# Mean-square matmuls placed inside half-token chunks at the layer boundaries, with an extra discarded matmul after each

A Trainium2 kernel in raw Bass, reviewed for correctness before it was run.

## The reference

~~~python
import jax, jax.numpy as jnp
from jax import lax
import numpy as np
D_MODEL = 1024
BATCH = 1
SEQ = 512
DEPTH = 2
N_EVEN = (DEPTH + 1) // 2
N_ODD = DEPTH // 2
HEAD_DIM = 64
D_CONV_A = D_MODEL // 2
N_FOX_HEADS = (D_MODEL // 2) // HEAD_DIM
D_FOX = N_FOX_HEADS * HEAD_DIM
SHORT_CONV_WIDTH = 3
CONFORMER_CONV_WIDTH = 31
BLOCK_Q = 128
_FF_RAW = -(-8 * D_MODEL // 3)
D_FF = -(-_FF_RAW // 256) * 256
RMS_EPS = 1e-6
LN_EPS = 1e-5
OFF_GB = 0
OFF_GC = OFF_GB + D_CONV_A
OFF_XA = OFF_GC + D_CONV_A
OFF_Q = OFF_XA + D_CONV_A
OFF_K = OFF_Q + D_FOX
OFF_V = OFF_K + D_FOX
OFF_F = OFF_V + D_FOX
D_IN_EVEN = OFF_F + N_FOX_HEADS
def rms_norm(x, g):
    xf = x.astype(jnp.float32)
    y = xf * lax.rsqrt(jnp.mean(xf * xf, axis=-1, keepdims=True) + RMS_EPS)
    return (y * g.astype(jnp.float32)).astype(x.dtype)
def layer_norm(x, g, b):
    xf = x.astype(jnp.float32)
    mu = jnp.mean(xf, axis=-1, keepdims=True)
    xc = xf - mu
    var = jnp.mean(xc * xc, axis=-1, keepdims=True)
    y = xc * lax.rsqrt(var + LN_EPS)
    return (y * g.astype(jnp.float32) + b.astype(jnp.float32)).astype(x.dtype)
def causal_depthwise_conv(x, w):
    k_width, ch = w.shape
    return lax.conv_general_dilated(
        x, w[:, None, :].astype(x.dtype), window_strides=(1,),
        padding=[(k_width - 1, 0)], dimension_numbers=("NWC", "WIO", "NWC"),
        feature_group_count=ch)
def forgetting_attention(q, k, v, log_f):
    seq = q.shape[1]
    c = jnp.cumsum(log_f, axis=1).transpose(0, 2, 1)
    scale = HEAD_DIM ** -0.5
    outs = []
    for start in range(0, seq, BLOCK_Q):
        end = start + BLOCK_Q
        s = jnp.einsum("bqhd,bkhd->bhqk", q[:, start:end], k[:, :end],
                       preferred_element_type=jnp.float32) * scale
        bias = c[:, :, start:end, None] - c[:, :, None, :end]
        mask = (start + jnp.arange(BLOCK_Q))[:, None] >= jnp.arange(end)[None, :]
        s = jnp.where(mask, s + bias, -jnp.inf)
        p = jax.nn.softmax(s, axis=-1)
        outs.append(jnp.einsum("bhqk,bkhd->bqhd", p.astype(v.dtype), v[:, :end]))
    return jnp.concatenate(outs, axis=1)
def shortconv_fox_mixer(h, w_in, b_f, conv_w, w_out):
    bsz, seq, _ = h.shape
    proj = h @ w_in
    gate_b = proj[..., OFF_GB:OFF_GC]
    gate_c = proj[..., OFF_GC:OFF_XA]
    xa = proj[..., OFF_XA:OFF_Q]
    y_a = gate_b * causal_depthwise_conv(gate_c * xa, conv_w)
    q = proj[..., OFF_Q:OFF_K].reshape(bsz, seq, N_FOX_HEADS, HEAD_DIM)
    k = proj[..., OFF_K:OFF_V].reshape(bsz, seq, N_FOX_HEADS, HEAD_DIM)
    v = proj[..., OFF_V:OFF_F].reshape(bsz, seq, N_FOX_HEADS, HEAD_DIM)
    log_f = jax.nn.log_sigmoid((proj[..., OFF_F:] + b_f).astype(jnp.float32))
    y_b = forgetting_attention(q, k, v, log_f).reshape(bsz, seq, D_FOX)
    return jnp.concatenate([y_a, y_b.astype(h.dtype)], axis=-1) @ w_out
def conformer_conv_module(h, w_pw1, b_pw1, w_dw, b_dw, ln_g, ln_b, w_pw2, b_pw2):
    a, g = jnp.split(h @ w_pw1 + b_pw1, 2, axis=-1)
    u = a * jax.nn.sigmoid(g)
    u = causal_depthwise_conv(u, w_dw) + b_dw
    u = jax.nn.silu(layer_norm(u, ln_g, ln_b))
    return u @ w_pw2 + b_pw2
def swiglu_ffn(h, w_ffn_in, w_ffn_out):
    g, u = jnp.split(h @ w_ffn_in, 2, axis=-1)
    return (jax.nn.silu(g) * u) @ w_ffn_out
def first_inputs(seed: int = 0) -> dict:
    key = jax.random.key(seed)
    ks = jax.random.split(key, 20)
    f32 = jnp.float32
    nrm = lambda k, shape, s: (jax.random.normal(k, shape, f32) * s)
    gain = lambda k, shape: 1.0 + 0.05 * jax.random.normal(k, shape, f32)
    return {
        "x": jax.random.normal(ks[0], (BATCH, SEQ, D_MODEL), f32),
        "norm_mix_pre": gain(ks[1], (DEPTH, D_MODEL)),
        "norm_mix_post": gain(ks[2], (DEPTH, D_MODEL)),
        "norm_ffn_pre": gain(ks[3], (DEPTH, D_MODEL)),
        "norm_ffn_post": gain(ks[4], (DEPTH, D_MODEL)),
        "w_in": nrm(ks[5], (N_EVEN, D_MODEL, D_IN_EVEN), D_MODEL ** -0.5),
        "b_forget": 1.0 + 3.0 * jax.random.uniform(ks[6], (N_EVEN, N_FOX_HEADS), f32),
        "w_short_conv": nrm(ks[7], (N_EVEN, SHORT_CONV_WIDTH, D_CONV_A), SHORT_CONV_WIDTH ** -0.5),
        "w_out": nrm(ks[8], (N_EVEN, D_CONV_A + D_FOX, D_MODEL), (D_CONV_A + D_FOX) ** -0.5),
        "w_pw1": nrm(ks[9], (N_ODD, D_MODEL, 2 * D_MODEL), D_MODEL ** -0.5),
        "b_pw1": nrm(ks[10], (N_ODD, 2 * D_MODEL), 0.02),
        "w_dw": nrm(ks[11], (N_ODD, CONFORMER_CONV_WIDTH, D_MODEL), CONFORMER_CONV_WIDTH ** -0.5),
        "b_dw": nrm(ks[12], (N_ODD, D_MODEL), 0.02),
        "ln_g": gain(ks[13], (N_ODD, D_MODEL)),
        "ln_b": nrm(ks[14], (N_ODD, D_MODEL), 0.02),
        "w_pw2": nrm(ks[15], (N_ODD, D_MODEL, D_MODEL), D_MODEL ** -0.5),
        "b_pw2": nrm(ks[16], (N_ODD, D_MODEL), 0.02),
        "w_ffn_in": nrm(ks[17], (DEPTH, D_MODEL, 2 * D_FF), D_MODEL ** -0.5),
        "w_ffn_out": nrm(ks[18], (DEPTH, D_FF, D_MODEL), D_FF ** -0.5),
    }
def first_block(x, norm_mix_pre, norm_mix_post, norm_ffn_pre, norm_ffn_post,
              w_in, b_forget, w_short_conv, w_out,
              w_pw1, b_pw1, w_dw, b_dw, ln_g, ln_b, w_pw2, b_pw2,
              w_ffn_in, w_ffn_out):
    h = x
    for layer in range(DEPTH):
        j = layer // 2
        u = rms_norm(h, norm_mix_pre[layer])
        if layer % 2 == 0:
            m = shortconv_fox_mixer(u, w_in[j], b_forget[j], w_short_conv[j], w_out[j])
        else:
            m = conformer_conv_module(u, w_pw1[j], b_pw1[j], w_dw[j], b_dw[j],
                                      ln_g[j], ln_b[j], w_pw2[j], b_pw2[j])
        h = h + rms_norm(m, norm_mix_post[layer])
        f = swiglu_ffn(rms_norm(h, norm_ffn_pre[layer]), w_ffn_in[layer], w_ffn_out[layer])
        h = h + rms_norm(f, norm_ffn_post[layer])
    return h
N_A_LAYERS = DEPTH // 2
N_B_LAYERS = DEPTH - N_A_LAYERS
HG_EXPAND = 128
HG_HEADS = D_MODEL // HG_EXPAND
HG_DV = D_MODEL // HG_HEADS
HG_CHUNK = 32
ATT_HEAD_DIM = 64
ATT_Q_HEADS = D_MODEL // ATT_HEAD_DIM
ATT_KV_HEADS = 2
ATT_GROUP = ATT_Q_HEADS // ATT_KV_HEADS
WINDOW = 128
D_FF_2 = 2816
CONV_WIDTH = 3
EPS = 1e-6
F32 = jnp.float32
def rms_norm_2(x, g):
    xf = x.astype(F32)
    xf = xf * lax.rsqrt(jnp.mean(xf * xf, axis=-1, keepdims=True) + EPS)
    return (xf * g.astype(F32)).astype(x.dtype)
def alibi_slopes(n_heads):
    return jnp.asarray(2.0 ** (-8.0 * np.arange(1, n_heads + 1) / n_heads), F32)
def hgrn2_chunked(q, k, v, logf):
    b_, s_, h_, dk = q.shape
    dv = v.shape[-1]
    n_chunks = s_ // HG_CHUNK
    def to_chunks(t):
        return t.reshape(b_, n_chunks, HG_CHUNK, h_, t.shape[-1]).transpose(1, 0, 3, 2, 4)
    qc, kc, vc, gc = to_chunks(q), to_chunks(k), to_chunks(v), to_chunks(logf)
    causal = jnp.tril(jnp.ones((HG_CHUNK, HG_CHUNK), bool))[:, :, None]
    def step(state, inp):
        qb, kb, vb, gb = inp
        cum = jnp.cumsum(gb, axis=2)
        o_inter = jnp.einsum('bhtk,bhkv->bhtv', qb * jnp.exp(cum), state)
        rel = cum[:, :, :, None, :] - cum[:, :, None, :, :]
        decay = jnp.exp(jnp.where(causal, rel, -jnp.inf))
        scores = jnp.einsum('bhtk,bhsk,bhtsk->bhts', qb, kb, decay)
        o_intra = jnp.einsum('bhts,bhsv->bhtv', scores, vb)
        last = cum[:, :, -1:, :]
        new_state = (jnp.exp(last[:, :, 0, :])[..., None] * state
                     + jnp.einsum('bhsk,bhsv->bhkv', kb * jnp.exp(last - cum), vb))
        return new_state, o_inter + o_intra
    s0 = jnp.zeros((b_, h_, dk, dv), F32)
    _, o = lax.scan(step, s0, (qc, kc, vc, gc))
    return o.transpose(1, 0, 3, 2, 4).reshape(b_, s_, h_, dv)
def hgrn2_mixer(x, w_in, lower_bound, out_norm, w_out):
    b_, s_, _ = x.shape
    q, f, i, g = jnp.split(x @ w_in, 4, axis=-1)
    q = jax.nn.silu(q.astype(F32)) * HG_EXPAND ** -0.5
    forget = lower_bound + (1.0 - lower_bound) * jax.nn.sigmoid(f.astype(F32))
    logf = jnp.log(forget)
    k = 1.0 - forget
    heads = lambda t: t.reshape(b_, s_, HG_HEADS, -1)
    o = hgrn2_chunked(heads(q), heads(k), heads(i.astype(F32)), heads(logf))
    o = rms_norm_2(o, out_norm) * jax.nn.silu(heads(g.astype(F32)))
    return o.reshape(b_, s_, D_MODEL).astype(x.dtype) @ w_out
def shared_kv(h, kv_norm, w_kv):
    b_, s_, _ = h.shape
    k, v = jnp.split(rms_norm_2(h, kv_norm) @ w_kv, 2, axis=-1)
    return (k.reshape(b_, s_, ATT_KV_HEADS, ATT_HEAD_DIM),
            v.reshape(b_, s_, ATT_KV_HEADS, ATT_HEAD_DIM))
def swa_sink_attention(x, k, v, w_q, sinks, w_o):
    b_, s_, _ = x.shape
    nb = s_ // WINDOW
    q = (x @ w_q).reshape(b_, nb, WINDOW, ATT_KV_HEADS, ATT_GROUP, ATT_HEAD_DIM)
    def band(t):
        tb = t.reshape(b_, nb, WINDOW, ATT_KV_HEADS, ATT_HEAD_DIM)
        prev = jnp.pad(tb[:, :-1], ((0, 0), (1, 0), (0, 0), (0, 0), (0, 0)))
        return jnp.concatenate([prev, tb], axis=2)
    kb, vb = band(k), band(v)
    scores = jnp.einsum('bnqkgd,bnskd->bnkgqs', q.astype(F32), kb.astype(F32)) * ATT_HEAD_DIM ** -0.5
    q_idx = jnp.arange(WINDOW)[:, None] + WINDOW
    k_idx = jnp.arange(2 * WINDOW)[None, :]
    dist = q_idx - k_idx
    key_abs = (jnp.arange(nb) * WINDOW)[:, None] + jnp.arange(2 * WINDOW)[None, :] - WINDOW
    valid = ((dist >= 0) & (dist < WINDOW))[None] & (key_abs >= 0)[:, None, :]
    slopes = alibi_slopes(ATT_Q_HEADS).reshape(ATT_KV_HEADS, ATT_GROUP)
    scores = scores - slopes[:, :, None, None] * dist.astype(F32)
    scores = jnp.where(valid[None, :, None, None], scores, -jnp.inf)
    sink = sinks.astype(F32).reshape(ATT_KV_HEADS, ATT_GROUP)[None, None, :, :, None, None]
    m = jnp.maximum(jnp.max(scores, axis=-1, keepdims=True), sink)
    e = jnp.exp(scores - m)
    probs = e / (jnp.sum(e, axis=-1, keepdims=True) + jnp.exp(sink - m))
    out = jnp.einsum('bnkgqs,bnskd->bnqkgd', probs, vb.astype(F32))
    return out.reshape(b_, s_, ATT_Q_HEADS * ATT_HEAD_DIM).astype(x.dtype) @ w_o
def conv_ffn(x, w_up, conv_w, conv_b, w_down):
    s_ = x.shape[1]
    gate, val = jnp.split(x @ w_up, 2, axis=-1)
    gp = jnp.pad(gate, ((0, 0), (CONV_WIDTH - 1, 0), (0, 0)))
    conv = conv_b
    for j in range(CONV_WIDTH):
        conv = conv + conv_w[j] * gp[:, j:j + s_]
    return (jax.nn.silu(conv) * val) @ w_down
def second_inputs(seed: int = 0) -> dict:
    key = jax.random.key(seed)
    ks = jax.random.split(key, 18)
    D = D_MODEL
    HQD = ATT_Q_HEADS * ATT_HEAD_DIM
    KVD = ATT_KV_HEADS * ATT_HEAD_DIM
    def w(k, shape, fan_in):
        return jax.random.normal(k, shape, F32) * fan_in ** -0.5
    def gain(k, shape):
        return 1.0 + 0.02 * jax.random.normal(k, shape, F32)
    return {
        'x': jax.random.normal(ks[0], (BATCH, SEQ, D), F32),
        'hg_norm': gain(ks[1], (N_A_LAYERS, D)),
        'hg_w_in': w(ks[2], (N_A_LAYERS, D, 4 * D), D),
        'hg_lb_logits': 0.1 * jax.random.normal(ks[3], (N_A_LAYERS + 1, D), F32),
        'hg_out_norm': gain(ks[4], (N_A_LAYERS, HG_DV)),
        'hg_w_out': w(ks[5], (N_A_LAYERS, D, D), D),
        'kv_norm': gain(ks[6], (D,)),
        'w_kv': w(ks[7], (D, 2 * KVD), D),
        'attn_norm': gain(ks[8], (N_B_LAYERS, D)),
        'attn_w_q': w(ks[9], (N_B_LAYERS, D, HQD), D),
        'attn_sinks': 0.5 * jax.random.normal(ks[10], (N_B_LAYERS, ATT_Q_HEADS), F32),
        'attn_w_o': w(ks[11], (N_B_LAYERS, HQD, D), HQD),
        'ffn_norm': gain(ks[12], (DEPTH, D)),
        'ffn_w_up': w(ks[13], (DEPTH, D, 2 * D_FF_2), D),
        'ffn_conv_w': w(ks[14], (DEPTH, CONV_WIDTH, D_FF_2), CONV_WIDTH),
        'ffn_conv_b': 0.02 * jax.random.normal(ks[15], (DEPTH, D_FF_2), F32),
        'ffn_w_down': w(ks[16], (DEPTH, D_FF_2, D), D_FF_2),
        'final_norm': gain(ks[17], (D,)),
    }
def second_block(x, hg_norm, hg_w_in, hg_lb_logits, hg_out_norm, hg_w_out, kv_norm, w_kv,
              attn_norm, attn_w_q, attn_sinks, attn_w_o, ffn_norm, ffn_w_up, ffn_conv_w,
              ffn_conv_b, ffn_w_down, final_norm):
    lower_bounds = jnp.cumsum(jax.nn.softmax(hg_lb_logits.astype(F32), axis=0), axis=0)
    h = x
    k_sh, v_sh = None, None
    for layer in range(DEPTH):
        if layer < N_A_LAYERS:
            a = layer
            h = h + hgrn2_mixer(rms_norm_2(h, hg_norm[a]), hg_w_in[a], lower_bounds[a],
                                hg_out_norm[a], hg_w_out[a])
        else:
            bi = layer - N_A_LAYERS
            if bi == 0:
                k_sh, v_sh = shared_kv(h, kv_norm, w_kv)
            h = h + swa_sink_attention(rms_norm_2(h, attn_norm[bi]), k_sh, v_sh,
                                       attn_w_q[bi], attn_sinks[bi], attn_w_o[bi])
        h = h + conv_ffn(rms_norm_2(h, ffn_norm[layer]), ffn_w_up[layer], ffn_conv_w[layer],
                         ffn_conv_b[layer], ffn_w_down[layer])
    return rms_norm_2(h, final_norm)
def setup_inputs(seed=0):
    out = dict(first_inputs(seed))
    for name, value in second_inputs(seed + 1).items():
        if name != "x":
            out[name + "_2"] = value
    return out
def reference(
    x, norm_mix_pre, norm_mix_post, norm_ffn_pre, norm_ffn_post, w_in, b_forget, w_short_conv,
    w_out, w_pw1, b_pw1, w_dw, b_dw, ln_g, ln_b, w_pw2, b_pw2, w_ffn_in, w_ffn_out, hg_norm_2,
    hg_w_in_2, hg_lb_logits_2, hg_out_norm_2, hg_w_out_2, kv_norm_2, w_kv_2, attn_norm_2,
    attn_w_q_2, attn_sinks_2, attn_w_o_2, ffn_norm_2, ffn_w_up_2, ffn_conv_w_2, ffn_conv_b_2,
    ffn_w_down_2, final_norm_2,
):
    x = first_block(
        x, norm_mix_pre, norm_mix_post, norm_ffn_pre, norm_ffn_post, w_in, b_forget,
        w_short_conv, w_out, w_pw1, b_pw1, w_dw, b_dw, ln_g, ln_b, w_pw2, b_pw2, w_ffn_in,
        w_ffn_out,
    )
    return second_block(
        x, hg_norm_2, hg_w_in_2, hg_lb_logits_2, hg_out_norm_2, hg_w_out_2, kv_norm_2, w_kv_2,
        attn_norm_2, attn_w_q_2, attn_sinks_2, attn_w_o_2, ffn_norm_2, ffn_w_up_2, ffn_conv_w_2,
        ffn_conv_b_2, ffn_w_down_2, final_norm_2,
    )
_drawn_inputs = setup_inputs
def setup_inputs(seed=0):
    import zlib
    import numpy as np
    out = dict(_drawn_inputs(seed))
    spreads = {}
    factors = {'b_pw1': 4.04,
     'ln_b': 4.315,
     'hg_norm_2': 6.962,
     'hg_lb_logits_2': 8.0,
     'hg_out_norm_2': 8.0,
     'kv_norm_2': 8.0,
     'attn_norm_2': 8.0,
     'attn_sinks_2': 8.0,
     'ffn_norm_2': 5.213,
     'ffn_conv_b_2': 8.0,
     'final_norm_2': 2.837}
    for name, (base, spread) in spreads.items():
        noise = np.random.default_rng([zlib.crc32(name.encode()), seed]).standard_normal(out[name].shape)
        drawn = base * np.exp(spread * noise) if base else spread * noise
        out[name] = __import__('jax').numpy.asarray(drawn.astype(out[name].dtype))
    for name, factor in factors.items():
        out[name] = (out[name] * factor).astype(out[name].dtype)
    return out
~~~

## The kernel before

This version passed the check below.

Parts that the change does not touch are left out, as marked.

~~~python
from contextlib import ExitStack
import concourse.bass as bass
from concourse import mybir
F32 = mybir.dt.float32
F32R = mybir.dt.float32r
U32 = mybir.dt.uint32
ALU = mybir.AluOpType
ACT = mybir.ActivationFunctionType
AX_X = mybir.AxisListType.X
P = 128
T = 512
D = 1024
KC = D // P
TT = T // P
FF = 2816
FC = FF // P
FOX_HEADS, FOX_DIM = 8, 64
FOX_HALVES = (((0, (0, 3)), (1, (1, 2))), ((1, (1, 2)), (0, (3,))), ((0, (3,)), (1, (2,))), ((0, (3,)),))
HG_HEADS = 8
SWA_HEADS, SWA_DIM, WINDOW = 16, 64, 128
SHORT_TAPS, LONG_TAPS, FFN_TAPS = 3, 31, 3
RMS_EPS, LN_EPS = 1e-6, 1e-5
LOW_ROW = 32
NEVER = -1e30
LEVELS = (1, 2, 4, 8, 16, 32, 64)
FINE = 6
RING = 4
SLOT_PAD = 64
HALVED_AT = 16
AHEAD = 3
PER_FOX_HEAD = 12
HALF = FC // 2
FQ_BANKS = (0, 1, 2, 3, 6, 7)
OUT_NEXT = {"c": tuple(range(KC)), "d": (1, 2, None) + tuple(range(3, KC))}
OUT_BANKS = {"c": (0, 1, 2, 3), "d": (0, 1, 3, 2)}
HEAD_AT = (3, 4, 5, 6)
PHASES = 4
SHIFTS = 16
CHANNELS = P // SHIFTS
GROUPS = P // CHANNELS
TAPS = SHIFTS - PHASES
STEPS = 3
COLS = T // PHASES
LEAD = 32
LAGS = SHIFTS // PHASES
REACH = COLS + (STEPS - 1) * TAPS // PHASES
LONG = REACH + LAGS - 1
FIRST = LEAD - LONG_TAPS + 1 + PHASES - 1
WINDOW_TAPS = (STEPS - 1) * TAPS + PHASES
CONV_RING = 4
CONV_LAG = 3
TILES = P // 32
TAPS_AT = 48
LANDED = 16 * LAGS
FIRST_TAPS = 3
HT = T // 2
PAIRS = KC // 2
SLOT_PARTS = (
# ... lines 59 to 69 left out
SLOT, N_SLOTS = starts(SLOT_PARTS)
VEC_PARTS = (
# ... lines 72 to 78 left out
VEC, N_VEC = starts(VEC_PARTS)
STATS = ("a_pre", "a_post", "a_fpre", "a_fpost", "b_pre", "b_post", "b_fpre", "b_fpost",
         "c_pre", "c_fpre", "d_pre", "d_fpre", "final")
DIRECT = ("c_head",)
ORDER = STATS[:5] + ("b_var",) + STATS[5:9] + DIRECT + STATS[9:]
SQ, _ = starts([(s, KC) for s in ORDER])
LATE = ("a_post", "a_fpost", "b_post", "b_fpost", "final")
POSTS = LATE[:4]
ACC, _ = starts([(s, 3 + 2 * 3 if s == "final" else 3 + 2 * 4 if s in POSTS else KC - 1) for s in STATS])
SUM, _ = starts([(s, 2 if s in LATE else 1) for s in STATS])
USED, _ = starts([(s, KC) for s in DIRECT])
RS, _ = starts([(s, HG_HEADS if s == "c_head" else 2 if s in LATE else 1) for s in ORDER])
SPLITS = ("a_pre", "a_gate", "a_fpre", "b_pre", "b_ln", "b_fpre", "c_pre", "c_out", "c_fpre", "d_kv", "d_q", "d_fpre")
HALVED = ("a_fpre", "b_pre", "b_fpre", "c_pre")
SPLIT, _ = starts([(s, 4 if s == "a_gate" else 2 * KC if s in HALVED else KC) for s in SPLITS])
VALUE, _ = starts([("a_gate", 4), ("b_ln", KC), ("c_out", KC)])
TOK, _ = starts([(s, 1) for s in ("a_pre", "c_pre")])
RESID, _ = starts([(s, KC) for s in ("a_mix", "a_ffn", "b_mix", "b_ffn", "c_mix", "c_ffn", "d_mix", "d_ffn")])
MADE_IN = ("a_mix", "a_ffn", "b_mix", "b_ffn")
NORMED, _ = starts([(s, KC) for s in MADE_IN])
MADE, _ = starts([(s, KC + 4) for s in MADE_IN])
OUT_HALF, _ = starts([(s, 3 if "ffn" in s else 2) for s in MADE_IN + ("d_ffn",)])
FULL, _ = starts([(s, 3 if s in "ab" else 6) for s in "abcd"])
HID, _ = starts([(s, FC) for s in "abcd"])
CONVG, _ = starts([(s, 2 * FC) for s in "cd"])
BOUNDARY = {
# ... lines 105 to 125 left out
HALVED_SLOTS = halved_slots()
# ... lines 127 to 138 left out
def build(nc, weights, vectors, squares, select_d, masks_d, x_t, out_t):
    with ExitStack() as ctx:
        def sb(name, shape, dt, where=ctx):
            return where.enter_context(nc.sbuf_tensor(name, shape, dt))
        def sem(name):
            return ctx.enter_context(nc.semaphore(name))
        h = sb("h", [P, KC, T], F32)
        with ExitStack() as one:
            m = sb("m", [P, KC, T], F32, one)
        u_hi = sb("u_hi", [P, KC, T], F32R)
        u_lo = sb("u_lo", [P, KC, T], F32R)
        with ExitStack() as landing:
# ... lines 151 to 224 left out
        with ExitStack() as ffn:
            hid_hi = sb("hid_hi", [P, FC, T], F32R, ffn)
            hid_lo = sb("hid_lo", [P, FC, T], F32R, ffn)
            gconv = sb("gconv", [P, 2, T], F32, ffn)
        banks = ctx.enter_context(nc.psum_tensor("bank", [P, 8, T], F32))
        bank = [banks[:, i, :] for i in range(8)]
        STAT, TOK_STAT = bank[4], bank[5]
# ... lines 232 to 291 left out
        def phase_bank(c):
            return spread_bank(c)[:, :].rearrange("p (r j) -> p r j", r=PHASES)
        def tokens(half):
            return slice(HT * half, HT * half + HT)
        def half_bank(stat, half, pair):
            return bank[(0 if "f" in stat else 4) + 2 * half + pair]
        def stat_bank(stat, half):
# ... lines 299 to 322 left out
        B_ITEMS = conformer_order()
# ... lines 324 to 333 left out
        gated_dram = nc.dram_tensor("gated_dram", (CONV_RING, GROUPS, CHANNELS * PHASES, LONG), F32).ap()
        block = ctx.enter_context(nc.Block())
        @block.sync
        def _(sp):
# ... lines 338 to 400 left out
            for half in range(2):
                t = tokens(half)
                for pair in range(0, PAIRS, 2):
                    sp.wait_ge(y_ready, PAIRS * half + pair + 1)
# ... lines 405 to 411 left out
        def _(pe):
# ... lines 413 to 452 left out
                    ready(k)
                    for e in range(2):
                        last = product(outs[e][:, :], weight(w_hi, s + e, k), weight(w_lo, s + e, k), xh[:, k, :], xl[:, k, :],
                                       k == 0, k == KC - 1)
                        if k == KC - 1:
                            last.then_inc(slot_done, 1)
            def three_chunks(s, outs, xh, xl, ready_hi, ready_lo):
                pe.wait_ge(w_ready, s + 3)
                for k in range(KC - 1):
                    ready_hi(k)
                    for n in range(3):
                        for w in (w_hi, w_lo):
                            pe.matmul(outs[n][:, :], weight(w, s + n, k), xh[:, k, :], start=(k == 0 and w is w_hi), stop=False)
                    if k:
                        ready_lo(k - 1)
                        for n in range(3):
                            pe.matmul(outs[n][:, :], weight(w_hi, s + n, k - 1), xl[:, k - 1, :], start=False, stop=False)
                ready_lo(KC - 1)
                for n in range(3):
                    j = s + n
                    pe.matmul(outs[n][:, :], weight(w_hi, j, KC - 2), xl[:, KC - 2, :], start=False, stop=False)
                    product(outs[n][:, :], weight(w_hi, j, KC - 1), weight(w_lo, j, KC - 1), xh[:, KC - 1, :], xl[:, KC - 1, :],
                            False, True).then_inc(slot_done, 1)
            def token_major(s, banks, first, final, free=None):
                pe.wait_ge(w_ready, s + 1)
                for t in range(TT):
                    if free:
                        free(t)
                    for k in range(2):
                        xs = slice(t * P, (t + 1) * P)
                        kk = 2 * first + k
                        last = product(banks[t][:, :], u_hi[:, kk, xs], u_lo[:, kk, xs],
                                       weight(w_hi, s, k, 512), weight(w_lo, s, k, 512),
                                       kk == 0, final and k == 1)
                last.then_inc(slot_done, 1)
            def final_sums(half):
                to = stat_bank("final", half)[:, tokens(half)]
                pe.wait_ge(acc_ready, ACC["final"] + 3 + 3 * (half + 1))
                pe.matmul(to, ones[:, :], acc[:, tokens(half)], start=True, stop=False)
                pe.wait_ge(sq_ready, SQ["final"] + 6 + 3 * half)
                pe.matmul(to, ones[:, :], sq[:, 1, HT:T], start=False, stop=True).then_inc(sum_full, 1)
            def mean_square(name):
                pe.wait_ge(acc_ready, ACC[name] + KC - 1)
                pe.matmul(STAT[:, :], ones[:, :], acc[:, :], start=True, stop=True).then_inc(sum_full, 1)
                if name in TOK:
                    for t in range(TT):
                        last = pe.matmul(TOK_STAT[:, t:t + 1], acc[:, t * P:(t + 1) * P], ones[:, 0:1], start=True, stop=True)
                    last.then_inc(tok_full, 1)
            def normed_input(name):
                return lambda k: pe.wait_ge(u_ready, SPLIT[name] + k + 1)
            def high_input(name):
                return lambda: pe.wait_ge(uh_ready, SPLIT[name] + 1)
            def half_chunk(s, half, out, xh, xl, ready=None, between=None, between_at=4):
                pe.wait_ge(w_ready, s + 1)
                for k in range(KC):
                    if ready:
                        ready(k)
                    if between and k == between_at:
                        between()
                    last = product(out, weight(w_hi, s, k), weight(w_lo, s, k), xh[:, k, tokens(half)], xl[:, k, tokens(half)],
                                   k == 0, k == KC - 1)
                return last
            def turn(s, out, x):
                pe.wait_ge(w_ready, s + 1)
                pe.matmul(out, weight(w_hi, s, 0), x[:, 0, HALVED_AT:HALVED_AT + HT], start=True, stop=True, skip_group_check=True)
            def post_sums(stat, half):
                to = stat_bank(stat, half)[:, tokens(half)]
                pe.wait_ge(acc_ready, ACC[stat] + 3 + 4 * (half + 1))
                pe.matmul(to, ones[:, :], acc[:, tokens(half)], start=True, stop=True).then_inc(sum_full, 1)
            def halved_out(stat, part, xh, xl, ready, ready_hi=None):
                s = SLOT[part]
                if ready_hi:
                    three_chunks(s, bank[0:3], xh, xl, ready_hi, ready)
                else:
                    two_chunks(s, bank[0:2], xh, xl, ready)
                    chunk(s + 2, 0, bank[2][:, :], xh, xl)
                chunk(s + 3, 0, bank[3][:, :], xh, xl)
                turn(s + 4, half_bank(stat, 0, 0)[:, tokens(0)], xh)
                for n in range(4):
                    last = half_chunk(s + 4 + n, 0, half_bank(stat, 0, n // 2)[:, tokens(n % 2)], xh, xl)
                    if n % 2:
                        last.then_inc(out_half, 1)
                for n in range(4):
                    half_chunk(s + 4 + n, 1, half_bank(stat, 1, n // 2)[:, tokens(n % 2)], xh, xl,
                               between=(lambda: post_sums(stat, 0)) if n == 0 else None, between_at=5).then_inc(slot_done, 1)
            def halved_in(stat, s):
                made, _, _, split = BOUNDARY[stat]
                for n in range(4):
                    pe.wait_ge(made_ready, MADE[made] + (4 + 2 * (n + 1) if "f" in stat else n + 1))
                    half_chunk(s + n, 0, bank[n][:, tokens(0)], u_hi, u_lo,
                               ready=(lambda k: pe.wait_ge(u_ready, SPLIT[split] + k + 1)) if n == 0 else None,
                               between=(lambda: post_sums(stat, 1)) if n == 1 else None, between_at=7)
                for ks in (range(2), range(2, 4), range(4, KC)):
                    for n in range(2):
                        for k in ks:
                            if n == 0:
                                pe.wait_ge(u_ready, SPLIT[split] + KC + k + 1)
                            last = product(bank[n][:, tokens(1)], weight(w_hi, s + n, k), weight(w_lo, s + n, k),
                                           u_hi[:, k, tokens(1)], u_lo[:, k, tokens(1)], k == 0, k == KC - 1)
                            if k == KC - 1:
                                last.then_inc(slot_done, 1)
                half_chunk(s + 2, 1, bank[2][:, tokens(1)], u_hi, u_lo).then_inc(slot_done, 1)
                half_chunk(s + 3, 1, bank[3][:, tokens(1)], u_hi, u_lo).then_inc(slot_done, 1)
                pe.wait_ge(made_ready, MADE[made] + KC + 4)
            def first_whole(s, out, split):
                chunk(s, 0, out, u_hi, u_lo, ks=range(2))
                mean_square(split)
                chunk(s, 0, out, u_hi, u_lo, ks=range(2, KC))
            def out_chunks(part, xh, xl, free, ready, ready_hi=None):
                s = SLOT[part]
                two_chunks(s, bank[0:2], xh, xl, ready, ready_hi)
                for n in range(2, KC):
                    free(n)
                    chunk(s + n, 0, bank[n % 4][:, :], xh, xl)
            def added(resid):
                def free(n):
                    if n >= 4:
                        pe.wait_ge(h_ready, RESID[resid] + n - 3)
                return free
            def feed_forward(l):
                s0, s1 = SLOT[f"{l}_ffn_in"], SLOT[f"{l}_ffn_out"]
                halved = l in "ab"
                def gates(i, b):
                    after(pe, scaled_ready, HID[l] + 2 * i + b - 1 if not isinstance(i, int) or i else 0)
                    chunk(s0 + 2 * b, i, hidden_bank(l, i, b, 0)[:, :], u_hi, u_lo)
                def values(i, b):
                    after(pe, ht_ready, HID[l] + 2 * i + b - 1 if not isinstance(i, int) or i else 0)
                    chunk(s0 + 2 * b + 1, i, hidden_bank(l, i, b, 1)[:, :], u_hi, u_lo)
                if halved:
                    halved_in(f"{l}_post", s0)
                    first_whole(s0 + 4, hidden_bank(l, 1, 0, 0)[:, :], f"{l}_fpre")
                    chunk(s0 + 5, 0, hidden_bank(l, 1, 0, 1)[:, :], u_hi, u_lo)
                    chunk(s0 + 6, 0, hidden_bank(l, 1, 1, 0)[:, :], u_hi, u_lo)
                    pe.wait_ge(rs_ready, RS[f"{l}_fpre"] + 1)
                    chunk(s0 + 7, 0, hidden_bank(l, 1, 1, 1)[:, :], u_hi, u_lo)
                else:
                    two_chunks(s0, bank[0:2], u_hi, u_lo, normed_input(f"{l}_fpre"), high_input(f"{l}_fpre"))
                    gates(0, 1)
                    mean_square(f"{l}_fpre")
                    values(0, 1)
                with pe.Fori(loops_from(l), FC // 2) as i:
                    for b in range(2):
                        gates(i, b)
                        values(i, b)
                def back(half, n, i=0, first=False, final=False):
                    s = s1 + HALF * half + n
                    pe.wait_ge(w_ready, s + RING * i + 1)
                    if half == 0:
                        pe.wait_ge(hid_ready, HID[l] + 2 * n + 2 * RING * i + 2)
                    for c in range(4):
                        for kk in range(2):
                            xs = [x[:, 2 * n + kk, :] if isinstance(i, int) else
                                  x[:, bass.ds(2 * RING * i + 2 * n + kk, 1), :].rearrange("p o t -> p (o t)")
                                  for x in (hid_hi, hid_lo)]
                            ws = [weight(w, s, 4 * kk + c, i=i) for w in (w_hi, w_lo)]
                            last = product(bank[4 * (1 - half) + c][:, :], *ws, *xs, first and kk == 0, final and kk == 1)
                        if final and c < 3:
                            last.then_inc(out_full, 1)
                    last.then_inc(slot_done, 1)
                def into_half(n, half, c, kk):
                    alone = l == "d" and half == 1 and c == 3
                    out = (bank[4] if alone else half_bank("d_fpost", half, c // 2))[:, tokens(c % 2)]
                    xh, xl = (x[:, 2 * n + kk, tokens(half)] for x in (hid_hi, hid_lo))
                    wh, wl = (weight(w, s1 + HALF + n, 4 * kk + c) for w in (w_hi, w_lo))
                    first, final = n == 0 and kk == 0 and (c % 2 == 0 or alone), n == HALF - 1 and kk == 1
                    return out, wh, wl, xh, xl, first, final
                def half_product(out, wh, wl, xh, xl, first, final):
                    pe.matmul(out, wh, xh, start=first, stop=False, skip_group_check=True)
                    pe.matmul(out, wh, xl, start=False, stop=False, skip_group_check=True)
                    return pe.matmul(out, wl, xh, start=False, stop=final, skip_group_check=True)
                def back_half_by_half(n):
                    pe.wait_ge(w_ready, s1 + HALF + n + 1)
                    for half in range(2):
                        for c in range(4):
                            if l == "d" and (n, half, c) == (0, 1, 3):
                                pe.wait_ge(h_ready, RESID["d_ffn"] + 1)
                            for kk in range(2):
                                last = half_product(*into_half(n, half, c, kk))
                    last.then_inc(slot_done, 1)
                def back_halved(n, half, between=None, between_at=(1, 0)):
                    pe.wait_ge(w_ready, s1 + HALF + n + 1)
                    for c in range(4):
                        for kk in range(2):
                            if between and (c, kk) == between_at:
                                between()
                            last = half_product(*into_half(n, half, c, kk))
                        if n == HALF - 1 and (c == 1 or c == 3 and half == 0):
                            last.then_inc(out_half, 1)
                    if half:
                        last.then_inc(slot_done, 1)
                for half in range(2):
                    if half:
                        pe.wait_ge(ht_ready, HID[l] + FC)
                    if half and l in "abd":
                        turn(s1 + HALF, half_bank(f"{l}_fpost", 0, 0)[:, tokens(0)], hid_hi)
                    if half and l == "d":
                        for n in range(HALF - 4):
                            back_half_by_half(n)
                        for n in range(HALF - 4, HALF):
                            back_halved(n, 0)
                        for c in range(4):
                            for n in range(HALF - 4, HALF):
                                if c == 1 and n == HALF - 3:
                                    final_sums(0)
                                for kk in range(2):
                                    last = half_product(*into_half(n, 1, c, kk))
                                if c == 3:
                                    last.then_inc(slot_done, 1)
                            if c in (1, 2):
                                last.then_inc(out_half, 1)
                        continue
                    if half and halved:
                        for n in range(HALF - 4):
                            back_half_by_half(n)
                        for n in range(HALF - 4, HALF):
                            back_halved(n, 0)
                        for n in range(HALF - 4, HALF):
                            back_halved(n, 1, (lambda: post_sums(f"{l}_fpost", 0)) if n == HALF - 4 else None, (2, 1))
                        continue
                    back(half, 0, first=True)
                    with pe.Fori(0, 2) as i:
                        for n in range(1, 1 + RING):
                            back(half, n, i)
                    back(half, 9)
                    back(half, 10, final=True)
            pe.wait_ge(consts_made, 2)
            keep_awake(bank[7], 18)
            for n in range(8):
                if n >= 4:
                    pe.wait_ge(qk_evac, n - 3)
                chunk(n, 0, bank[n % 4][:, :], u_hi, u_lo, ready=normed_input("a_pre") if n == 0 else None)
                if n == 2:
                    mean_square("a_pre")
            pe.wait_ge(wf_ready, 1)
            pe.wait_ge(rs_ready, RS["a_pre"] + 1)
            for i in range(KC // TILES):
                for g in range(TILES):
                    k, final = TILES * i + g, i == KC // TILES - 1
                    last = pe.matmul(bank[4][32 * g:32 * g + 32, :], wf_gain[:, k, :, :].rearrange("p r n -> p (r n)"), h[:, k, :],
                                     start=(i == 0), stop=final)
                    if final:
                        last.then_inc(f_full, 1)
            for n in range(4):
                if n == 1:
                    pe.wait_ge(f_evac, 2)
                    pe.matmul(bank[5][0:32, :], f_rows[:, :], f_part[:, :], start=True, stop=True).then_inc(f_sum, 1)
                token_major(SLOT["a_v"] + n, bank, n, n == 3, (lambda t: pe.wait_ge(qk_evac, 5 + t)) if n == 0 else None)
            pe.wait_ge(consts_landed, 48)
            pe.wait_ge(rounded, 3)
            def scores(hd):
                e, c = hd % 2, hd // 2
                for qb in range(TT):
                    w = (qb + 1) * P
                    if hd > 0:
                        pe.wait_ge(pt_ready, 4 * (hd - 1) + qb + 1)
                    s = bank[4 + qb]
                    pe.matmul(s[:, 0:w], aq[:, e, c, qb * P:w], ak[:, e, c, 0:w], start=True, stop=False)
                    pe.matmul(s[:, 0:w], aq_sel[:, e, c, qb * P:w], ak_sum[:, e, c, 0:w], start=False, stop=False)
                    pe.matmul(s[:, qb * P:w], ident_r[:, :], causal[:, :], start=False, stop=True).then_inc(scores_ready, 1)
            def transposes(hd):
                pe.wait_ge(p_ready, 4 * hd + 4)
                for kt in range(TT):
                    for qb in range(kt, TT):
                        last = pe.transpose(bank[4 + kt][:, qb * P:(qb + 1) * P], ap[:, qb, kt * P:(kt + 1) * P], ident)
                    last.then_inc(pt_full, 1)
            def values(hd):
                if hd:
                    pe.wait_ge(ol_ready, 2 * hd)
                for kt in range(TT):
                    pe.wait_ge(pt_ready, 4 * hd + kt + 1)
                    for half, qbs in FOX_HALVES[kt]:
                        q = slice(qbs[0], qbs[-1] + 1, max(qbs[-1] - qbs[0], 1))
                        o = bank[3][rows_of(half), :].rearrange("p (b n) -> p b n", n=P)[:, q, :]
                        of = apt[:, kt, :].rearrange("p (b n) -> p b n", n=P)[:, q, :]
                        last = pe.matmul(o, av[:, kt, hd * FOX_DIM:(hd + 1) * FOX_DIM], of, start=(kt == 0), stop=(kt == qbs[-1]))
                        if kt == qbs[-1]:
                            last.then_inc(o_ready, 1)
            def conv_slot(n, ks=range(KC)):
                c, kind = n // 3, n % 3
                if ks[0] > 0:
                    pass
                elif n < 3:
                    pe.wait_ge(a_evac, TT)
# ... lines 736 to 739 left out
                else:
                    pe.wait_ge(ut_ready, VALUE["a_gate"] + c)
                chunk(SLOT["a_conv"] + n, 0, bank[kind][:, :], u_hi, u_lo, ks=ks)
            pe.wait_ge(c_low, 3)
            pe.wait_ge(qkl_ready, 16)
# ... lines 745 to 797 left out
            for what, n in B_ITEMS:
                if what == "slot" and n >= 4:
# ... lines 800 to 802 left out
                    if n > 5:
                        pe.wait_ge(b_evac, n - 3)
                    chunk(SLOT["b_in"] + n, 0, pointwise_bank(n)[:, :], u_hi, u_lo)
                    if n == 2 * CONV_LAG + 4:
                        pe.wait_ge(conv_made, 1)
# ... lines 808 to 824 left out
            keep_awake(bank[0], 20)
            halved_out("b_post", "b_out", by_hi, by_lo, normed_input("b_ln"), lambda k: pe.wait_ge(uh_ready, SPLIT["b_ln"] + k + 1))
            feed_forward("b")
            halved_in("b_fpost", SLOT["c_fq"])
            first_whole(SLOT["c_fq"] + 4, bank[FQ_BANKS[4]][:, :], "c_pre")
            for n in range(5, 16):
                after(pe, c_evac, n - 5)
                chunk(SLOT["c_fq"] + n, 0, bank[FQ_BANKS[n % 6]][:, :], u_hi, u_lo)
            def value_slot(n):
                def free(t):
# ... lines 835 to 839 left out
            def gate_slot(n):
                if n < 2:
                    pe.wait_ge(co_evac, n + 1)
                else:
                    pe.wait_ge(g_evac, n - 1)
                chunk_low_last(SLOT["c_g"] + n, bank[n % 2][:, :], u_hi, u_lo)
            def head_square(hd):
                pe.wait_ge(sq_ready, SQ["c_head"] + hd + 1)
# ... lines 848 to 856 left out
            N_LEVEL = 1 + len(LEVELS)
            PER_HEAD = 1 + 3 * 8
# ... lines 859 to 949 left out
            pe.wait_ge(h_ready, RESID["c_ffn"] + 6)
            two_chunks(SLOT["d_kv"], bank[0:2], u_hi, u_lo, normed_input("d_kv"))
            mean_square("d_pre")
            def window_scores(c):
# ... lines 954 to 1010 left out
            def query_slot(n, ks):
                if n >= 4 and not ks[0]:
                    pe.wait_ge(d_q_evac, n - 1)
                chunk_low_last(SLOT["d_q"] + n, bank[n % 2][:, :], u_hi, u_lo, ks)
            two_chunks(SLOT["d_q"], bank[2:4], u_hi, u_lo, normed_input("d_q"), high_input("d_q"))
            pe.wait_ge(d_kv_evac, 2)
            for t in range(TT):
# ... lines 1018 to 1056 left out
        def _(act):
# ... lines 1058 to 1091 left out
            def scaled_input(split, resid, chunks=range(KC)):
                for c in chunks:
                    act.wait_ge(x_landed[c] if resid is None else h_ready, 16 if resid is None else RESID[resid] + c + 1)
                    act.activation(u_hi[:, c, :], h[:, c, :], ACT.Identity, scale=pre_gain(split, c)).then_inc(uh_ready, 1)
            def first_slots(s, stat):
                for n in range(3):
# ... lines 1098 to 1102 left out
            def half_root(stat, half):
                n, t = RS[stat] + half, tokens(half)
                act.wait_ge(sum_full, SUM[stat] + half + 1)
                act.activation(rs[:, t], stat_bank(stat, half)[:, t], ACT.Ln, bias=eps[:, 0:1], scale=1.0 / D).then_inc(rs_ln, 1)
# ... lines 1107 to 1115 left out
            def keep_pair(stat, half, pair):
                n, src = 4 + 2 * pair, half_bank(stat, half, pair)
                if half:
                    act.wait_ge(acc_ready, ACC[stat] + 5 + 2 * pair)
# ... lines 1120 to 1126 left out
                for i in range(2):
                    keep(stat, n + i, src[:, tokens(i)], tokens(half))
            def half_input(stat, half, chunks):
                made, _, _, split = BOUNDARY[stat]
                for c in chunks:
                    act.wait_ge(h_ready, RESID[made] + PAIRS * half + c // 2 + 1)
                    act.activation(u_hi[:, c, tokens(half)], h[:, c, tokens(half)], ACT.Identity, scale=pre_gain(split, c))\
                       .then_inc(uh_ready, 1)
            def boundary(stat, last, s):
# ... lines 1136 to 1173 left out
            def feed_forward(l, second):
                s0, s1 = SLOT[f"{l}_ffn_in"], SLOT[f"{l}_ffn_out"]
                def pair(i, b, over=True):
                    j = 2 * i + b
# ... lines 1178 to 1212 left out
            def halved_ffn_out(l):
                stat, s = f"{l}_fpost", SLOT[f"{l}_ffn_out"]
                way_back(l, 0)
                for n in range(4):
# ... lines 1217 to 1553 left out
            for half in range(2):
                t, n = tokens(half), RS["final"] + half
                for pair in range(2):
                    act.wait_ge(h_ready, RESID["d_ffn"] + 4 + 2 * half + pair + 1)
                    act.wait_ge(acc_ready, ACC["final"] + (3 * half + 2 + pair if half else 2 + pair))
                    if half and pair:
                        act.activation(sq[:, 1, tokens(0)], h[:, 6, t], ACT.Square).then_inc(sq_ready, 1)
                        act.wait_ge(h_ready, RESID["d_ffn"] + 9)
                        act.activation(sq[:, 1, tokens(1)], h[:, 7, t], ACT.Square).then_inc(sq_ready, 1)
                        continue
                    act.activation(sq[:, pair, :].rearrange("p (c t) -> p c t", c=2), h[:, 4 + 2 * pair:6 + 2 * pair, t], ACT.Square)\
# ... lines 1565 to 1575 left out
        def _(dve):
# ... lines 1577 to 1600 left out
            def scaled_low(split, c):
                dve.wait_ge(uh_ready, SPLIT[split] + c + 1)
                dve.scalar_tensor_tensor(out=u_lo[:, c, :], in0=h[:, c, :], scalar=pre_gain(split, c), in1=u_hi[:, c, :].bitcast(F32),
                                         op0=ALU.mult, op1=ALU.subtract).then_inc(u_ready, 1)
            def add_pair(stat, half, pair):
                t = tokens(half)
                dve.wait_ge(sq_ready, SQ[stat] + 5 + 2 * half + pair)
                for i in range(2):
                    n = ACC[stat] + 3 + 4 * half + 2 * pair + i
                    dve.wait_ge(acc_ready, n if pair + i else ACC[stat] + 3)
                    dve.tensor_tensor(acc[:, t], acc[:, t], sq[:, pair, tokens(i)], ALU.add).then_inc(acc_ready, 1)
            def half_norm(stat, half, low_before):
                made, _, _, split = BOUNDARY[stat]
                t = tokens(half)
                scale = rs[:, t].unsqueeze(1).to_broadcast([P, 2, HT])
                dve.wait_ge(rs_ready, RS[stat] + half + 1)
                for step in range(PAIRS + 2):
# ... lines 1618 to 1628 left out
                    if step >= 2:
                        for c in (2 * step - 4, 2 * step - 3):
                            dve.wait_ge(uh_ready, SPLIT[split] + KC * half + c + 1)
                            dve.scalar_tensor_tensor(out=u_lo[:, c, t], in0=h[:, c, t], scalar=pre_gain(split, c),
                                                     in1=u_hi[:, c, t].bitcast(F32), op0=ALU.mult, op1=ALU.subtract)\
                               .then_inc(u_ready, 1)
            def boundary(stat, s):
# ... lines 1636 to 1679 left out
            def feed_forward(l, second):
# ... lines 1681 to 1683 left out
                def pair(i, b):
# ... lines 1685 to 1711 left out
                    dve.wait_ge(t2_ready, HID[l] + j + 1)
                    hi, lo = at(hid_hi, j, i), at(hid_lo, j, i)
                    dve.tensor_scalar(hi, ut[:, b, :], 1.0, None, ALU.mult).then_inc(hh_ready, 1)
                    dve.wait_ge(hh_ready, HID[l] + j + 1)
# ... lines 1716 to 1737 left out
            def halved_ffn_out(l):
                stat, s = f"{l}_fpost", SLOT[f"{l}_ffn_out"]
                way_back(l, 0)
                sum_squares(stat, range(1, 4))
# ... lines 1742 to 1817 left out
            for hd in range(FOX_HEADS):
# ... lines 1819 to 1830 left out
                def conv_made_of(n):
# ... lines 1832 to 1855 left out
                    if kind == 2:
                        dve.wait_ge(sconv, 4 * c + 4)
                        split_value("a_gate", c, lambda dst: dve.tensor_tensor(dst, ay[:, :], bank[2][:, :], ALU.mult))
                    else:
                        low_over(SLOT["a_conv"] + n)
# ... lines 1861 to 1933 left out
            TAPS_AFTER_SLOT, TAPS_AFTER_GATED = {4: 0, 6: 1, 8: 3, 10: 5, 12: 6, 14: 7}, {3: 2, 4: 4}
# ... lines 1935 to 2097 left out
            def head_norm(hd):
                dve.wait_ge(cg_mul, hd + 1)
                dve.wait_ge(rs_ready, RS["c_head"] + hd + 1)
                split_value("c_out", hd, lambda dst: dve.tensor_tensor(
                    dst, cg[:, hd, :], rs_head[:, :] if hd < 4 else ca[:, hd - 4, :], ALU.mult))
            def head_low(hd):
# ... lines 2104 to 2245 left out
            for half in range(2):
                t = tokens(half)
                def add_pair_out(pair):
                    of = h[:, 4 + 2 * pair:6 + 2 * pair, t]
                    dve.wait_ge(out_half, OUT_HALF["d_ffn"] + 2 * half + pair + 1)
                    dve.tensor_tensor(of, of, half_bank("d_fpost", half, pair)[:, :].rearrange("p (c t) -> p c t", c=2), ALU.add)\
                       .then_inc(h_ready, 1)
                def add_last_out(n):
                    dve.tensor_tensor(h[:, n, t], h[:, n, t], (bank[4] if n == 7 else half_bank("d_fpost", 1, 1))[:, tokens(n % 2)], ALU.add).then_inc(h_ready, 1)
                def add_square(i):
                    dve.wait_ge(sq_ready, SQ["final"] + 4 + 2 * half + i // 2 + 1)
                    dve.wait_ge(acc_ready, ACC["final"] + 3 + (3 * half + i if i else 0))
                    dve.tensor_tensor(acc[:, t], acc[:, t], sq[:, i // 2, tokens(i % 2)], ALU.add).then_inc(acc_ready, 1)
                add_pair_out(0)
                if half:
# ... lines 2261 to 2281 left out
def kernel(**inputs):
# ... lines 2283 to 2338 left out
    for name, v in arrays.items():
        arrays[name] = v = np.ascontiguousarray(v)
        args.append(nc.dram_tensor(f"{name}_dram", v.shape, mybir.dt.from_np(v.dtype), kind="ExternalInput").ap())
    args.append(nc.dram_tensor("out_dram", (P, KC, T), F32, kind="ExternalOutput").ap())
# ... lines 2343 to 2347 left out
~~~

## The change

At the boundaries, `post_sums` breaks into a run of float32r weight matmuls with one plain float32 ones-matmul. The change has `post_sums` issue `turn` straight afterwards: a discarded half-width matmul in the weights' own format, so the switch back is taken there and not by the next real product. Each caller passes a resident weight slot, an input that is already present and a PSUM half that a later `start=True` matmul will overwrite.

~~~diff
--- before.py
+++ after.py
@@ -514,12 +514,13 @@
                 return last
             def turn(s, out, x):
                 pe.wait_ge(w_ready, s + 1)
                 pe.matmul(out, weight(w_hi, s, 0), x[:, 0, HALVED_AT:HALVED_AT + HT], start=True, stop=True, skip_group_check=True)
-            def post_sums(stat, half):
+            def post_sums(stat, half, s, beside, x):
                 to = stat_bank(stat, half)[:, tokens(half)]
                 pe.wait_ge(acc_ready, ACC[stat] + 3 + 4 * (half + 1))
                 pe.matmul(to, ones[:, :], acc[:, tokens(half)], start=True, stop=True).then_inc(sum_full, 1)
+                turn(s, beside, x)
             def halved_out(stat, part, xh, xl, ready, ready_hi=None):
                 s = SLOT[part]
                 if ready_hi:
                     three_chunks(s, bank[0:3], xh, xl, ready_hi, ready)
@@ -533,16 +534,16 @@
                     if n % 2:
                         last.then_inc(out_half, 1)
                 for n in range(4):
                     half_chunk(s + 4 + n, 1, half_bank(stat, 1, n // 2)[:, tokens(n % 2)], xh, xl,
-                               between=(lambda: post_sums(stat, 0)) if n == 0 else None, between_at=5).then_inc(slot_done, 1)
+                               between=(lambda: post_sums(stat, 0, s + 4, half_bank(stat, 1, 1)[:, tokens(0)], xh)) if n == 0 else None, between_at=5).then_inc(slot_done, 1)
             def halved_in(stat, s):
                 made, _, _, split = BOUNDARY[stat]
                 for n in range(4):
                     pe.wait_ge(made_ready, MADE[made] + (4 + 2 * (n + 1) if "f" in stat else n + 1))
                     half_chunk(s + n, 0, bank[n][:, tokens(0)], u_hi, u_lo,
                                ready=(lambda k: pe.wait_ge(u_ready, SPLIT[split] + k + 1)) if n == 0 else None,
-                               between=(lambda: post_sums(stat, 1)) if n == 1 else None, between_at=7)
+                               between=(lambda: post_sums(stat, 1, s + 1, bank[0][:, tokens(1)], u_hi)) if n == 1 else None, between_at=7)
                 for ks in (range(2), range(2, 4), range(4, KC)):
                     for n in range(2):
                         for k in ks:
                             if n == 0:
@@ -666,9 +667,9 @@
                             back_half_by_half(n)
                         for n in range(HALF - 4, HALF):
                             back_halved(n, 0)
                         for n in range(HALF - 4, HALF):
-                            back_halved(n, 1, (lambda: post_sums(f"{l}_fpost", 0)) if n == HALF - 4 else None, (2, 1))
+                            back_halved(n, 1, (lambda: post_sums(f"{l}_fpost", 0, s1 + 2 * HALF - 4, bank[6][:, tokens(0)], hid_hi)) if n == HALF - 4 else None, (2, 1))
                         continue
                     back(half, 0, first=True)
                     with pe.Fori(0, 2) as i:
                         for n in range(1, 1 + RING):
~~~

## The check

The check is the build for the chip, then a run in the instruction-level simulator with its race detector on. The run must end, and the outputs must be finite and agree with the reference within bounds. The ways it can end:

A. it passes
B. a data race: two accesses to the same memory (SBUF, PSUM or DRAM) that nothing orders, a PSUM bank conflict among them
C. a semaphore race: a wait that different increments can meet, or an increment or clear that is not ordered with a wait and can change what the wait sees
D. deadlock or hang: instructions wait on each other for ever, whether the build finds the cycle, the simulator stops, or the run times out
E. NaN or inf turns up in an output or on the way
F. wrong values: finite, but they differ from the reference by more than the check allows
G. a read of memory that was never written or still holds another tile's data, or an access out of bounds
H. the build refuses the kernel: no space, an operand or instruction that the hardware rules do not allow, or a check of the builder such as low-precision accumulation
I. the chip stops the program with an error

## The review, before the run

`turn` writes 256 columns with `start=True, stop=True` and reads `weight(w_hi, s, 0)` and `x[:, 0, HALVED_AT:HALVED_AT + HT]`. With `HALVED_AT = 16` and `HT = 256`, the read covers tokens 16 to 271 of chunk 0. It has no semaphore increment. It sits after the ones-matmul that carries `.then_inc(sum_full, 1)`, so nothing waiting on `sum_full` waits for it.

**Accumulation groups.** By the Trainium skill (PSUM — Partial Sum Buffer), a starting matmul clears the written bits of its whole bank, on the 32-partition quadrants it writes, but no data. So `beside` must not share a bank with an open group.
- `halved_out`: the open group is in `half_bank(stat, 1, 0)`, bank 6, and `beside` is bank 7. Bank 7 is next written at n = 2 with a start. Safe.
- `halved_in`: the open group is in bank 1 and `beside` is bank 0, tokens 256–511. Bank 0's first half is finished and its data stays. Its second half is later started at `k == 0`. Safe.
- `back_halved`: the open groups are in banks 2 and 3, and `beside` is bank 6. Safe.

**PSUM readers.**
- Bank 7 in `halved_out`: the n = 2 chunk writes the same columns with no new wait in between, so the extra write needs no order that the old code lacked.
- Bank 0 in `halved_in`: the n = 0 wait on `made_ready` already released it.
- Bank 6 in `back_halved`: it held chunk 2 of the first FFN half. The wait `ACC[stat] + 3 + 4` should follow ACT's keep of that chunk, but the ACT lines are left out.
- `stat_bank` is also left out. If it named bank 0 or 6 in the matching case, the sum would be overwritten. For `halved_out` it cannot be bank 7, because the old n = 2 write would already have raced with the root.

**Weights.** Slots `s + 4`, `s + 1` and `s1 + 2 * HALF - 4` are the slots in use at each point. Their `slot_done` comes only after the second half. Each `w_ready` wait was already met. No semaphore count changes, so a deadlock is unlikely.

**Moving operand.** `xh` in `halved_out` and `hid_hi` in `back_halved` are complete for all 512 tokens and are not being rewritten. `u_hi` in `halved_in` is different, because it is filled half by half at that point. The real products there read only `xh[:, k, tokens(half)]`, tokens 0–255 in the first half. The new call passes `u_hi`, so `turn` also reads `u_hi[:, 0, 256:272]`.

The writer of those bytes is ACT's `half_input(stat, 1, ...)`: `act.activation(u_hi[:, c, tokens(half)], h[:, c, tokens(half)], ...)`, which for c = 0 writes tokens 256–511. The chain that releases it is:
1. PE's ones-matmul in `post_sums(stat, 1)` increments `sum_full`.
2. ACT's `half_root` waits `SUM[stat] + 2` and produces `rs`.
3. DVE's `half_norm` waits `RS[stat] + 2` and updates `h`, raising `h_ready`.
4. ACT waits `h_ready` at `RESID[made] + PAIRS + 1` and writes `u_hi`.

The chain leaves PE before `turn`. No later PE increment can close the gap. After `post_sums`, PE runs the last step of n = 1 and the first-half chunks n = 2 and 3, none with a `then_inc`. It then waits for `u_ready` at `SPLIT[split] + KC + 1`, which itself needs that ACT write. The 16-token read and the write are therefore unordered, on all 128 partitions, at every boundary through `halved_in`, the first being `a_post`.

In time the read probably finishes long before the write, and its result is discarded. Values would stay right and no NaN should follow: the bytes hold the previous `u_hi`. A detector that works from semaphore order still has a read and a write of the same bytes with no edge.

**Build.** The extra matmul has the form of the existing `turn` calls, with `skip_group_check=True`. The lambdas bind the enclosing `s`, not `half_chunk`'s. No new build risk is visible.

The least trusted place is `post_sums(stat, 1, s + 1, bank[0][:, tokens(1)], u_hi)`, because the 16-token offset carries the read over the half boundary.

Chances: A 10, B 83, C 1, D 1, E 0.5, F 2.5, G 1, H 1, I 0.
Forecast: B

## The result

The version read memory that it had not written, or went out of bounds.

~~~text
RuntimeError: Attempt to read data for sbuf tensor u_hi (id: 8) accessed memory that's potentially conflicting with
  - m (line 142, 
~~~

## The repair

A later version passed the same check. Against the failing version:

~~~diff
--- before.py
+++ after.py
@@ -509,46 +509,46 @@
                         ready(k)
                     if between and k == between_at:
                         between()
                     last = product(out, weight(w_hi, s, k), weight(w_lo, s, k), xh[:, k, tokens(half)], xl[:, k, tokens(half)],
                                    k == 0, k == KC - 1)
                 return last
             def turn(s, out, x):
                 pe.wait_ge(w_ready, s + 1)
                 pe.matmul(out, weight(w_hi, s, 0), x[:, 0, HALVED_AT:HALVED_AT + HT], start=True, stop=True, skip_group_check=True)
-            def post_sums(stat, half, s, beside, x):
+            def post_sums(stat, half, s, beside):
                 to = stat_bank(stat, half)[:, tokens(half)]
                 pe.wait_ge(acc_ready, ACC[stat] + 3 + 4 * (half + 1))
                 pe.matmul(to, ones[:, :], acc[:, tokens(half)], start=True, stop=True).then_inc(sum_full, 1)
-                turn(s, beside, x)
+                pe.matmul(beside, weight(w_hi, s, 0), slot_of(w_hi, s)[:, 512:512 + HT], start=True, stop=True, skip_group_check=True)
             def halved_out(stat, part, xh, xl, ready, ready_hi=None):
                 s = SLOT[part]
                 if ready_hi:
                     three_chunks(s, bank[0:3], xh, xl, ready_hi, ready)
                 else:
                     two_chunks(s, bank[0:2], xh, xl, ready)
                     chunk(s + 2, 0, bank[2][:, :], xh, xl)
                 chunk(s + 3, 0, bank[3][:, :], xh, xl)
                 turn(s + 4, half_bank(stat, 0, 0)[:, tokens(0)], xh)
                 for n in range(4):
                     last = half_chunk(s + 4 + n, 0, half_bank(stat, 0, n // 2)[:, tokens(n % 2)], xh, xl)
                     if n % 2:
                         last.then_inc(out_half, 1)
                 for n in range(4):
                     half_chunk(s + 4 + n, 1, half_bank(stat, 1, n // 2)[:, tokens(n % 2)], xh, xl,
-                               between=(lambda: post_sums(stat, 0, s + 4, half_bank(stat, 1, 1)[:, tokens(0)], xh)) if n == 0 else None, between_at=5).then_inc(slot_done, 1)
+                               between=(lambda: post_sums(stat, 0, s + 4, half_bank(stat, 1, 1)[:, tokens(0)])) if n == 0 else None, between_at=5).then_inc(slot_done, 1)
             def halved_in(stat, s):
                 made, _, _, split = BOUNDARY[stat]
                 for n in range(4):
                     pe.wait_ge(made_ready, MADE[made] + (4 + 2 * (n + 1) if "f" in stat else n + 1))
                     half_chunk(s + n, 0, bank[n][:, tokens(0)], u_hi, u_lo,
                                ready=(lambda k: pe.wait_ge(u_ready, SPLIT[split] + k + 1)) if n == 0 else None,
-                               between=(lambda: post_sums(stat, 1, s + 1, bank[0][:, tokens(1)], u_hi)) if n == 1 else None, between_at=7)
+                               between=(lambda: post_sums(stat, 1, s + 1, bank[0][:, tokens(1)])) if n == 1 else None, between_at=7)
                 for ks in (range(2), range(2, 4), range(4, KC)):
                     for n in range(2):
                         for k in ks:
                             if n == 0:
                                 pe.wait_ge(u_ready, SPLIT[split] + KC + k + 1)
                             last = product(bank[n][:, tokens(1)], weight(w_hi, s + n, k), weight(w_lo, s + n, k),
                                            u_hi[:, k, tokens(1)], u_lo[:, k, tokens(1)], k == 0, k == KC - 1)
                             if k == KC - 1:
                                 last.then_inc(slot_done, 1)
@@ -662,19 +662,19 @@
                             if c in (1, 2):
                                 last.then_inc(out_half, 1)
                         continue
                     if half and halved:
                         for n in range(HALF - 4):
                             back_half_by_half(n)
                         for n in range(HALF - 4, HALF):
                             back_halved(n, 0)
                         for n in range(HALF - 4, HALF):
-                            back_halved(n, 1, (lambda: post_sums(f"{l}_fpost", 0, s1 + 2 * HALF - 4, bank[6][:, tokens(0)], hid_hi)) if n == HALF - 4 else None, (2, 1))
+                            back_halved(n, 1, (lambda: post_sums(f"{l}_fpost", 0, s1 + 2 * HALF - 4, bank[6][:, tokens(0)])) if n == HALF - 4 else None, (2, 1))
                         continue
                     back(half, 0, first=True)
                     with pe.Fori(0, 2) as i:
                         for n in range(1, 1 + RING):
                             back(half, n, i)
                     back(half, 9)
                     back(half, 10, final=True)
             pe.wait_ge(consts_made, 2)
             keep_awake(bank[7], 18)
~~~

## Which parts matter

Each of these was run through the same check:

- only the part of the repair at lines 522 to 522 (from `turn(s, beside, x)`) of the failing version: passed the check

## Why

**The fault.** `turn(s, beside, x)` streams `x[:, 0, HALVED_AT:HALVED_AT + HT]`. With `HALVED_AT = 16` and `HT = 256` that is tokens 16 to 271 of chunk 0. In `halved_in` the caller passes `u_hi`, so the read goes 16 tokens past the half boundary. That is 64 bytes per partition, at bytes 1024 to 1087 of the chunk.

At that moment only the first half of `u_hi` chunk 0 is this boundary's new input. The real products beside it read `xh[:, k, tokens(half)]`, tokens 0 to 255, and wait for them on `u_ready`. For this boundary nothing has yet written tokens 256 to 511 of `u_hi`. ACT writes them in `half_input` only after `half_root`, `half_norm` and `h_ready`, a chain that starts from the `sum_full` increment of the ones-matmul just before `turn`.

**Why the message names m.** `m` is allocated inside `with ExitStack() as one:`, which closes before `u_hi` is allocated. Both are `[P, KC, T]` of four-byte elements, 16 KiB per partition, so `u_hi` can take exactly the bytes `m` gave back. Counting from the left-out marker that ends at line 138, line 142 is the `return where.enter_context(...)` of `sb`, through which `m` was made.

The likely content is the kept outputs of the mixer or feed-forward block that has just ended. `m` would hold them until `half_norm` scales them into `h`, after which `half_input` writes `u_hi` over the same place. For the second half that had not happened when `turn` ran. On that reading the 16 tokens still belonged to `m`. The message shows that the simulator refused a read of `u_hi` over bytes that conflict with `m`.

The other two callers pass `xh` and `hid_hi`. `hid_hi`, and `by_hi` in layer b, are other tensors, whose chunk 0 earlier products have already read over all 512 tokens. The allocation of `by_hi` and the value passed for layer a are in left-out lines. In both callers the passing version already had a `turn` that read the same columns of the same operand.

**The repair.** The run of parts decides. Replacing line 522 alone, `turn(s, beside, x)`, passed the check. The new matmul streams `slot_of(w_hi, s)[:, 512:512 + HT]`, so it reads only the weight slot already in use. It no longer touches `u_hi`.

This removes the read itself and does not merely hide it from the checker. The same step removes the unordered pair with ACT's later write of `u_hi` tokens 256 to 511.

The new line also drops the `w_ready` wait inside `turn`. The surrounding `half_chunk` or `back_halved` has already made that wait for the same slot. In `back_halved`, `s1 + 2 * HALF - 4` is `s1 + HALF + 7`, the slot of `n = HALF - 4 = 7`. The slot's `slot_done` follows later.

The shorter signature `post_sums(stat, half, s, beside)` and the three edited calls have nothing to do with the failure. They only take away an argument that is no longer used.

**Not settled.** The message is cut off after `line 142,`, and it names neither the reading instruction nor the boundary. By the code the first candidate is `halved_in` for `a_post`. The lines that write and read `m` are left out, so its content is inferred from its allocation and from `half_norm`. Whether the race detector would also have reported the pair had the read been allowed is not run. Keeping `u_hi` but reading only tokens 0 to 255 is not run either.

## On a chip

Probably only the checker objects: the product is discarded, since bank 0's second half is later started afresh, and the Trainium skill (PSUM — Partial Sum Buffer) says a starting matmul overwrites what it addresses. The stray read, or its race with ACT's write, could spoil only that discarded result. This rests on that page and the code; no chip run is shown.

## The review in hindsight

The review found the right call, the right 16 tokens (`u_hi[:, 0, 256:272]`) and the missing order against `half_input`, but chose B where the result is G.

The step that went wrong is "the bytes hold the previous `u_hi`." It assumed without checking that nothing else had owned those bytes since `u_hi` was last filled. G was given 1.

The allocation lines were printed: `with ExitStack() as one:` around `m = sb("m", [P, KC, T], F32, one)`, closed before `u_hi = sb("u_hi", [P, KC, T], F32R)`. Two buffers of one size, the first released before the second is made, point to shared bytes. The next question is which of the two owned the second half at that point. The lines that use `m` are left out, but the sharing alone called for much more weight on G, because the read comes before the write it was said to race with.

## What to carry to other kernels

A matmul whose result is thrown away still reads its operands, and the checker judges those reads like any other. When such an instruction is moved to a new place, compare its exact column range with what has been written there by then, above all where a buffer is filled half by half. Look up which other buffer shares the bytes, by following the scopes that release memory before the buffer is allocated. An operand that is already resident and in use by the neighbouring products, such as the weight slot here, avoided the question.
